# A change to a kernel

A Trainium2 kernel in raw Bass. Each change is traced through the code before it is run; then its result is given, and at the end why.

## The inputs

From the reference program:

~~~python
D_MODEL = 1024
BATCH = 1
SEQ = 256
DEPTH = 2
DEC_BATCH = 8
DEC_SEQ = 8
PAST_LEN = 2048
PAGE_SIZE = 128
N_MEM = 256
D_A = 512
K_A = 31
D_B = 1024
K_B = 4
H_B = 8
BW_B = D_B // H_B
LRU_C = 8.0
D_C = 512
H_C = 4
DH_C = D_C // H_C
N_BRANCH = 3
D_IN = 2 * D_A + 2 * D_B + D_C + N_BRANCH * D_MODEL
SPLITS = (2 * D_A, 2 * D_A + D_B, 2 * D_A + 2 * D_B, 2 * D_A + 2 * D_B + D_C)
D_FF = 2816
N_EXPERTS = 8
TOP_K = 2
D_FF_E = 2816
N_DENSE = (DEPTH + 1) // 2
N_MOE = DEPTH // 2
ALPHA = (2.0 * DEPTH) ** 0.25
BETA = (8.0 * DEPTH) ** -0.25
LN_EPS = 1e-5
kernel_name = 'hybrid_conv_rglru_memxattn_decoder_step'
~~~

The reference program's inputs, by name, type and shape:

~~~text
x_prompt: float32 [1, 256, 1024]
x_sample: float32 [8, 8, 1024]
state_conv_a: float32 [2, 8, 30, 512]
state_conv_b: float32 [2, 8, 3, 1024]
state_rglru: float32 [2, 8, 1024]
cache_mem_k: float32 [2, 8, 256, 4, 128]
cache_mem_v: float32 [2, 8, 256, 4, 128]
mem_prompt: float32 [1, 256, 1024]
w_in: float32 [2, 1024, 6656]
b_in: float32 [2, 6656]
w_conv_a: float32 [2, 31, 512]
b_conv_a: float32 [2, 512]
ln_a_g: float32 [2, 512]
ln_a_b: float32 [2, 512]
w_a_out: float32 [2, 512, 1024]
w_conv_b: float32 [2, 4, 1024]
b_conv_b: float32 [2, 1024]
w_rg_a: float32 [2, 8, 128, 128]
b_rg_a: float32 [2, 1024]
w_rg_x: float32 [2, 8, 128, 128]
b_rg_x: float32 [2, 1024]
lru_lambda: float32 [2, 1024]
w_b_out: float32 [2, 1024, 1024]
w_mem_kv: float32 [2, 1024, 1024]
w_c_out: float32 [2, 512, 1024]
w_mix_out: float32 [2, 1024, 1024]
ln1_g: float32 [2, 1024]
ln1_b: float32 [2, 1024]
w_ff_gate: float32 [1, 1024, 2816]
w_ff_up: float32 [1, 1024, 2816]
w_ff_down: float32 [1, 2816, 1024]
w_router: float32 [1, 1024, 8]
b_router: float32 [1, 8]
w_e_gate: float32 [1, 8, 1024, 2816]
w_e_up: float32 [1, 8, 1024, 2816]
w_e_down: float32 [1, 8, 2816, 1024]
ln2_g: float32 [2, 1024]
ln2_b: float32 [2, 1024]
~~~

## The kernel

This version passes the check below. Parts that the changes do not touch are left out, as marked.

~~~python
from contextlib import ExitStack
import concourse.bass as bass
from concourse import mybir
F32 = mybir.dt.float32
F32R = mybir.dt.float32r
I32 = mybir.dt.int32
U32 = mybir.dt.uint32
ALU = mybir.AluOpType
ACT = mybir.ActivationFunctionType
AX = mybir.AxisListType
P = 128
DEPTH = 2
D = 1024
KT = D // P
SEQ, DEC, DSEQ = 256, 8, 8
NSAMP = DEC * DSEQ
T = SEQ + NSAMP
TOK = [0, 128, T - 128]
DUP = 64
N_MEM = 256
D_A, K_A = 512, 31
D_B, K_B = 1024, 4
D_C, H_C = 512, 4
JA, JB, JC = D_A // P, D_B // P, D_C // P
# ... lines 25 to 33 left out
QSCALE = float(P) ** -0.5
LN_STEPS = len(TOK)
HIST = 1 + JB + 2 + JA
SLOTS = 6
E_SLOTS = 11
SPLITS = 3
AHEAD = 2
UNIT = 1024
# ... lines 42 to 48 stand in the diff
LEN_A = K_A - 1 + SEQ + DEC * SEG_A
LEN_B = K_B - 1 + SEQ + DEC * SEG_B
_c = 0
COL = {}
for _name, _n in (("b_in", D_IN // P), ("w_conv_a", JA * K_A), ("b_conv_a", JA), ("ln_a_g", JA), ("ln_a_b", JA),
# ... lines 54 to 60 left out
NJ = len(CHUNKS)
# ... lines 62 to 66 left out
NPOS = len(POSITIONS)
# ... lines 68 to 70 left out
MID = 3 * len(CHUNKS[0])
# ... lines 72 to 89 left out
ZA_U, ZA_G, ZB, ZG, ZQ, ZM = 0, JA, 2 * JA, 2 * JA + JB, 2 * JA + 2 * JB, 2 * JA + 2 * JB + JC
class Tile:
    def __init__(self, bank, use):
        self.bank, self.use, self.done = bank, use, None
class Plan:
# ... lines 95 to 97 left out
        self.next_bank = 0
        self.uses = [0] * BANKS
        self.unit_done = []
        self.unit_of = {}
        self.split = {}
    def tile(self, *key, bank=None):
        if bank is None:
            bank = self.next_bank
            self.next_bank = (bank + 1) % BANKS
        self.tiles[key] = Tile(bank, self.uses[bank])
        self.uses[bank] += 1
    def step(self, closes=(), unit=None, split=False):
        self.steps += 1
        for key in closes:
            if key not in self.tiles:
                self.tile(*key)
            self.tiles[key].done = self.steps
        if unit is not None:
            self.unit_of[unit] = len(self.unit_done)
            if split:
                self.split[len(self.unit_done)] = len(self.split)
            self.unit_done.append(self.steps)
# ... lines 120 to 127 left out
    def raw_unit(self, *key):
        self.unit_of[key] = len(self.unit_done)
        self.unit_done.append(self.steps)
def make_plan():
    p = Plan()
    for l in range(DEPTH):
        for n in range(2 * JA):
            p.step([(l, "za", n)], (l, "za", n), split=True)
        p.raw_unit(l, "mem", 0)
        p.raw_unit(l, "mem", 1)
        for n in range(JC):
            p.step([(l, "q", n)], (l, "q", n), split=True)
        for n in range(H_C):
            p.step([(l, "k", n)], (l, "k", n), split=True)
        for m in range(2):
# ... lines 143 to 155 stand in the diff
            p.step([(l, "pt", n)])
        for h in range(H_C):
# ... lines 158 to 164 stand in the diff
        for br, y in BRANCHES:
            for n in range(KT):
# ... lines 167 to 172 stand in the diff
                if y == "yb":
                    p.step([(l, y, n)], (l, y, n), split=True)
                elif n % 2 == 0:
                    p.step([(l, y, n)])
                    p.step([(l, y, n + 1)], (l, y, n // 2), split=True)
            if br == 2:
                for n in range(2 * JB):
                    p.step([(l, "rg", n)], (l, "rg", n // JB) if n % JB == JB - 1 else None)
        p.rows(l, "mix", KT)
        for k in range(KT):
            p.step([(l, "xt", k)])
# ... lines 184 to 196 left out
def trunk(nc, x0, x0T, chan, rows, hist, stream, router_w, router_b, experts,
          y, o_a, o_b, o_h, o_k, o_v):
    plan = make_plan()
    n_units = plan.loop_unit
    assert stream.shape[0] == n_units
    with ExitStack() as ctx:
# ... lines 203 to 217 left out
        ring = sb("ring", [P, SLOTS + 2 * SPLITS, UNIT])
        wh = place("wh", [P, SPLITS, UNIT], ring_at + 4 * UNIT * SLOTS, F32R)
        wl = place("wl", [P, SPLITS, UNIT], ring_at + 4 * UNIT * (SLOTS + SPLITS), F32R)
# ... lines 221 to 229 left out
        ones = sb("ones", [P, P])
# ... lines 231 to 235 left out
        stat = sb("stat", [P, 50])
# ... lines 237 to 254 left out
        def cut(n, a=None):
# ... lines 256 to 273 left out
        zb, w_b = blocks_of(v, JB, LEN_B), blocks_of(v, JB, T)
        v, sal = share(JA * T, ("sal", JA, T))
        sg = blocks_of(v, JA, T)
        v, sah = share(JA * T, ("sah", JA, T))
        ca = blocks_of(v, JA, T)
        cb = cut(JB * T, JB)
        v, oTl = share(JC * T, ("oTl", JC, T))
        qT, part = blocks_of(v, JC, T), blocks_of(v, 2, T)
        v = cut(DEC * P + H_C * N_MEM + 2 * D_C)
        qpad = blocks_of(v, DEC, P)
        kT = blocks_of(v[:, DEC * P:], H_C, N_MEM)
# ... lines 285 to 287 left out
        pp, mg = blocks_of(v, 10, N_MEM), blocks_of(v, KT, T)
# ... lines 289 to 349 left out
        slot_full = [sem(f"slot_full{s}") for s in range(SLOTS)]
# ... lines 351 to 363 left out
        evac = [sem(f"evac{b}") for b in range(BANKS)]
# ... lines 365 to 372 left out
        hi_done, lo_done = sem("hi_done"), sem("lo_done")
# ... lines 374 to 390 left out
        conv_a_tap = sem("conv_a_tap")
        negmax = sem("negmax")
        probs = sem("probs")
        dev_ready = sem("dev_ready")
# ... lines 395 to 404 left out
        def tile_of(*key):
            return plan.tiles[key]
        def bank(*key):
            return psum[:, plan.tiles[key].bank, :]
        mem_units = [plan.unit_of[l, "mem", n] for l in range(DEPTH) for n in range(2)]
        def filled(eng, *key):
            eng.wait_ge(mm_done, plan.tiles[key].done)
        def emptied(eng, *key):
            t = plan.tiles[key]
            eng.wait_ge(evac[t.bank], t.use + 1)
        def frees(ins, *key):
            ins.then_inc(evac[plan.tiles[key].bank], 1)
        def take(eng, *key):
            t = plan.tiles[key]
            if t.use:
                eng.wait_ge(evac[t.bank], t.use)
        def weights(eng, *key):
            u = plan.unit_of[key]
            slot_wait(eng, u)
            return ring[:, u % SLOTS, :]
        def slot_wait(eng, u):
            eng.wait_ge(slot_full[u % SLOTS], 16 * (u // SLOTS + 1))
        def parts(eng, *key):
            q = plan.split[plan.unit_of[key]]
            eng.wait_ge(lo_done, q + 1)
            return wh[:, q % SPLITS, :], wl[:, q % SPLITS, :]
        split_steps = [plan.unit_done[u] for u in plan.split]
        def make_hi(act, u):
            q = plan.split[u]
            slot_wait(act, u)
# ... lines 435 to 444 stand in the diff
                    u < sum(done <= step for done in plan.unit_done) + 2 * AHEAD)
        def samp(v):
            return v.rearrange("p (b t) -> p b t", b=DEC)
        def seg_a(j, k, n):
            return ua[:, j, K_A - 1 + SEQ:LEN_A].rearrange("p (b s) -> p b s", b=DEC)[:, :, k:k + n]
        def seg_b(j, k, n):
            return zb[:, j, K_B - 1 + SEQ:LEN_B].rearrange("p (b s) -> p b s", b=DEC)[:, :, k:k + n]
# ... lines 452 to 454 left out
        def ring_place(m):
            r = RING_ROW[SLOT_OF[m % NPOS]]
            return e_ring[:, (n_units + 2 * r) % SLOTS // 2 if r < SLOTS // 2 else r]
# ... lines 458 to 490 left out
        def _(sp):
            for u in range(n_units):
                if u - SLOTS in plan.split:
                    sp.wait_ge(lo_done, plan.split[u - SLOTS] + 1)
                elif u - SLOTS in mem_units:
                    sp.wait_ge(meml_ready, mem_units.index(u - SLOTS) + 1)
                elif u >= SLOTS:
                    sp.wait_ge(mm_done, plan.unit_done[u - SLOTS])
                sp.dma_start(ring[:, u % SLOTS, :], stream[u]).then_inc(slot_full[u % SLOTS], 16)
# ... lines 500 to 503 left out
            for m in range(LOAD_AHEAD):
# ... lines 505 to 507 left out
                elif r < SLOTS // 2:
                    for u in (n_units - SLOTS + 2 * r, n_units - SLOTS + 2 * r + 1):
                        sp.wait_ge(lo_done, plan.split[u] + 1)
# ... lines 511 to 544 left out
        def _(pool):
            pool.dma_start(cb, x0T).then_inc(xt_in, 16)
            pool.dma_start(par[:], chan.rearrange("l p c -> p l c")).then_inc(par_in, 16)
            pool.memset(ones[:], 1.0).then_inc(const_step, 1)
# ... lines 549 to 554 left out
            pool.wait_ge(const_step, 2)
            pool.affine_select(out=ident[:], in_=ident[:], compare_op=ALU.not_equal, fill=1.0, base=0,
# ... lines 557 to 569 stand in the diff
                    .then_inc(hist_in, 16)
# ... lines 571 to 593 stand in the diff
                    emptied(pool, l, "v", n)
                pool.dma_start(o_k[l], kT).then_inc(kv_out, 16)
# ... lines 596 to 598 left out
                for j in range(JA):
                    pool.tensor_copy(tail_a[:, j, 0, :], ua[:, j, SEQ:SEQ + K_A - 1]).then_inc(tails_ready, 1)
# ... lines 601 to 607 stand in the diff
                    pool.wait_ge(tail_b_out, 16 * l)
                    pool.wait_ge(h_out, 16 * l)
                for j in range(JB):
                    pool.tensor_copy(tail_b[:, j, 0, :], zb[:, j, SEQ:SEQ + K_B - 1]).then_inc(tails_ready, 1)
# ... lines 612 to 624 stand in the diff
                    pool.dma_start(brow, router_b.partition_broadcast(P)).then_inc(router_in, 16)
                pool.wait_ge(x_ready, LN_STEPS * (2 * l + 1))
# ... lines 627 to 664 left out
        def _(act):
            def ident_bias(out, in_, bias):
                return act.activation(out, in_, ACT.Identity, bias=bias)
            queue = list(plan.split)
# ... lines 669 to 675 stand in the diff
            split_for(tile_of(0, "za", 0).done)
            act.wait_ge(spl_ask, 1)
# ... lines 678 to 681 left out
            def made(*key):
                split_for(tile_of(*key).done)
                filled(act, *key)
            for l in range(DEPTH):
                for n in range(JA):
# ... lines 687 to 692 left out
                    frees(act.activation(sg[:, n], bank(l, "za", 2 * n + 1)[:, 0:T], ACT.Sigmoid,
                                         bias=col(l, "b_in", ZA_G + n)), l, "za", 2 * n + 1)
                split_for(tile_of(l, "q", 0).done)
                act.wait_ge(hist_ready, HIST * l + 1 + JB + 2)
                for n in range(JC):
# ... lines 698 to 700 left out
                    frees(ident_bias(qT[:, n], bank(l, "q", n)[:, 0:T], b), l, "q", n)
                for n in range(H_C):
                    made(l, "k", n)
                    frees(act.copy(kT[:, n], bank(l, "k", n)[:, 0:N_MEM]), l, "k", n)
                for n in range(2):
                    made(l, "v", n)
                    frees(act.copy(vm[:, n], bank(l, "v", n)), l, "v", n)
                def exponentials(n):
                    key = (l, "ps", n) if n < 8 else (l, "ss", n - 8)
                    split_for(tile_of(*key).done)
# ... lines 711 to 719 stand in the diff
                    b = col(l, "b_in", ZB + n)
                    ident_bias(zb[:, n, K_B - 1:K_B - 1 + SEQ], bank(l, "zb", n)[:, 0:SEQ], b)
# ... lines 722 to 728 stand in the diff
                                         bias=col(l, "b_in", ZG + n)), l, "zg", n)
                for n in range(H_C + 1):
                    made(l, "pt", n)
                    frees(act.copy(pT[:, n], bank(l, "pt", n)), l, "pt", n)
                def gates_of(br, n, before):
                    made(l, "g", br, n)
                    if before:
                        emptied(act, l, before, n)
                    frees(act.activation(gz[:, n], bank(l, "g", br, n)[:, 0:T], ACT.Sigmoid,
                                         bias=col(l, "b_in", ZM + KT * br + n)), l, "g", br, n)
                split_for(tile_of(l, "g", 2, 0).done)
# ... lines 740 to 748 left out
                split_for(tile_of(l, "yc", 1).done)
# ... lines 750 to 753 left out
                split_for(tile_of(l, "yc", 3).done)
# ... lines 755 to 757 left out
                split_for(tile_of(l, "yc", KT - 1).done)
# ... lines 759 to 764 left out
                act.wait_ge(conv_a_tap, K_A * (l + 1))
# ... lines 766 to 783 left out
                split_for(tile_of(l, "ya", 3).done)
# ... lines 785 to 790 left out
                    split_for(tile_of(l, "yb", n).done)
                    act.wait_ge(mg_ready, KT * l + n + 1)
                    act.copy(mgh[:, n], mg[:, n]).then_inc(mgh_ready, 1)
                split_for(tile_of(l, "mix", 0).done)
                layer_norm_std(act, 2 * l)
                if l % 2 == 0:
                    split_for(tile_of(l, "xt", 0).done)
# ... lines 798 to 813 left out
                    split_for(tile_of(l, "down", 0).done)
# ... lines 815 to 895 left out
        def _(dve):
            steps = [0]
            def link(ins):
                steps[0] += 1
                ins.then_inc(dve_step, 1)
                dve.wait_ge(dve_step, steps[0])
            def mac(out, in0, scalar, in1):
                return dve.scalar_tensor_tensor(out=out, in0=in0, scalar=scalar, in1=in1, op0=ALU.mult, op1=ALU.add)
            def over(v, n):
                return v.unsqueeze(1).to_broadcast([P, n, v.shape[-1]])
            def normalise(n, v):
# ... lines 907 to 912 left out
                for m, t in enumerate(TURN):
                    dve.wait_ge(std_ready, 3 * n + m + 1)
# ... lines 915 to 924 stand in the diff
                        dve.wait_ge(xg_ready, 3 * n + t)
                        dve.tensor_tensor(v[:, t - 1, :], v[:, t - 1, :], lnp[:, 1, :], ALU.add)\
                           .then_inc(x_ready, 1)
                dve.wait_ge(x_ready, 3 * (n + 1))
            def turned_lo(l, name, ln, first):
# ... lines 930 to 933 left out
                for k in range(KT):
                    filled(dve, l, name, k)
                    if k >= 3:
                        dve.wait_ge(xtl_ready, first + k - 2)
                    frees(dve.tensor_scalar(xaff[:, k % 3], bank(l, name, k)[:, 0:T], col(l, ln + "_g", k),
# ... lines 939 to 942 left out
            def residual(l, name):
                for t in TURN:
                    for c in range(2):
                        n = 2 * t + c
                        filled(dve, l, name, n)
                        frees(dve.scalar_tensor_tensor(out=x[:, t, 512 * c:512 * c + 512],
                                                       in0=x[:, t, 512 * c:512 * c + 512], scalar=ALPHA,
                                                       in1=bank(l, name, n), op0=ALU.mult, op1=ALU.add), l, name, n)
                for n in range(6):
                    emptied(dve, l, name, n)
            def hidden_lo(f):
# ... lines 954 to 959 stand in the diff
            dve.memset(eps_c[:], EPS).then_inc(eps_ready, 1)
            dve.wait_ge(par_in, 16)
            lam = par[:, :, COL["lam"]:COL["lam"] + JB]
            link(dve.tensor_scalar(lamw[:, 2], lam, -1.0, None, ALU.mult))
            dve.tensor_tensor(lamw[:, 0], lam, lamw[:, 2], ALU.min).then_inc(spl_ask, 1)
            dve.wait_ge(spl_exp, 1)
            link(dve.tensor_scalar(lamw[:, 0], lamw[:, 1], 2.0, None, ALU.add))
            link(dve.reciprocal(lamw[:, 0], lamw[:, 0]))
            link(dve.tensor_tensor(lamw[:, 0], lamw[:, 0], lamw[:, 1], ALU.mult))
            link(dve.tensor_tensor(lamw[:, 3], lamw[:, 0], lamw[:, 0], ALU.mult))
            link(dve.tensor_scalar(lamw[:, 4], lamw[:, 3], 1.0 / 17, 1.0 / 15, ALU.mult, ALU.add))
            for k in (13, 11, 9, 7, 5, 3, 1):
                link(dve.tensor_tensor(lamw[:, 4], lamw[:, 4], lamw[:, 3], ALU.mult))
# ... lines 973 to 979 left out
            for l in range(DEPTH):
                def conv_b(j0):
                    for j in (j0, j0 + 1):
                        emptied(dve, l, "zb", j)
                    for k in range(K_B):
                        for j in (j0, j0 + 1):
                            w = col(l, "w_conv_b", K_B * j + k)
                            for out, in_ in ((cb[:, j, 0:SEQ], zb[:, j, k:k + SEQ]),
                                             (samp(cb[:, j, SEQ:T]), seg_b(j, k, DSEQ))):
                                if k == 0:
                                    ins = dve.tensor_scalar(out, in_, w, col(l, "b_conv_b", j), ALU.mult, ALU.add)
                                else:
                                    ins = mac(out, in_, w, out)
                        if k < K_B - 1:
                            link(ins)
                        else:
                            ins.then_inc(conv_b_done, 1)
                dve.wait_ge(hist_ready, HIST * (l + 1))
                for j in range(JA):
                    if j == 3:
                        for n, u in enumerate(mem_units[2 * l:2 * l + 2]):
                            dve.wait_ge(memh_ready, 2 * l + n + 1)
                            dve.tensor_tensor(meml[:, 4 * n:4 * n + 4].rearrange("p a b -> p (a b)"),
# ... lines 1003 to 1008 stand in the diff
                    z = bank(l, "za", 2 * j)
                    dve.scalar_tensor_tensor(out=ua[:, j, K_A - 1:K_A - 1 + SEQ], in0=z[:, 0:SEQ], scalar=b,
                                             in1=sg[:, j, 0:SEQ], op0=ALU.add, op1=ALU.mult).then_inc(glu_done, 1)
                    dve.wait_ge(glu_done, 2 * (JA * l + j) + 1)
                    dve.scalar_tensor_tensor(out=seg_a(j, K_A - 1, DSEQ), in0=samp(z[:, SEQ:T]), scalar=b,
                                             in1=samp(sg[:, j, SEQ:T]), op0=ALU.add, op1=ALU.mult)\
                       .then_inc(glu_done, 1)
                    dve.wait_ge(glu_done, 2 * (JA * l + j + 1))
                    frees(dve.tensor_scalar(ca[:, j, 0:SEQ], ua[:, j, 0:SEQ], col(l, "w_conv_a", K_A * j),
                                            col(l, "b_conv_a", j), ALU.mult, ALU.add), l, "za", 2 * j)
# ... lines 1019 to 1058 stand in the diff
                dve.wait_ge(lna_norm, l + 1)
                dve.wait_ge(tail_a_out, 16 * (l + 1))
# ... lines 1061 to 1076 stand in the diff
                def add_gated(br, yk, n, done):
                    filled(dve, l, yk, n)
                    emptied(dve, l, "g", br, n)
# ... lines 1080 to 1115 stand in the diff
                    dve.wait_ge(mg_ready, KT * l + n + 1)
# ... lines 1117 to 1140 stand in the diff
                        frees(dve.tensor_tensor(dh[:, f % 2], bank(l, "u", f)[:, 0:T], dlin[:, f % 2], ALU.mult),
                              l, "u", f)
                        emptied(dve, l, "u", f)
# ... lines 1144 to 1153 stand in the diff
            dve.memset(slot[:], -1.0).then_inc(lg_zero, 1)
            dve.memset(rank[:], 0.0)
            dve.memset(ys_b, 0.0)
# ... lines 1157 to 1162 left out
            filled(dve, "logits")
            for t in range(3):
                ins = dve.tensor_tensor(lg[:, t, :], bank("logits")[:, NE * t:NE * t + NE], brow, ALU.add)
            frees(ins, "logits")
# ... lines 1167 to 1241 left out
            def turn(i, big):
                def gate_chunk(j):
# ... lines 1244 to 1248 left out
                    sg = sg_e if big else h_b
# ... lines 1250 to 1313 left out
            for m, t in enumerate(TURN):
# ... lines 1315 to 1319 left out
                mac(x[:, t, :], outs[:, t, 1, :], gates[:, t, 1:2], x[:, t, :]).then_inc(out_first, 1)
# ... lines 1321 to 1324 left out
        def _(pe):
            def product(out, lhs, rhs, k, n, **kw):
                return pe.matmul(out, lhs, rhs, start=(k == 0), stop=(k == n - 1), **kw)
            def step(ins):
                ins.then_inc(mm_done, 1)
# ... lines 1330 to 1365 left out
            for l in range(DEPTH):
# ... lines 1367 to 1371 left out
                for n in range(H_C):
                    blocks((l, "k", n), memh, meml, N_MEM)
                for c in range(4):
                    h, low = parts(pe, l, "v", c)
                    for m in range(2):
                        if c == 0:
                            take(pe, l, "v", m)
# ... lines 1379 to 1382 left out
                            pe.matmul(out, memh[:, k, ms], low[:, cs], start=False, stop=False)
                            ins = pe.matmul(out, meml[:, k, ms], h[:, cs], start=False, stop=(k == KT - 1))
                    step(ins)
# ... lines 1386 to 1396 stand in the diff
                    if b % 4 == 0:
                        take(pe, l, "ss", b // 4)
                    for h in range(H_C):
# ... lines 1400 to 1405 stand in the diff
                    take(pe, l, "pt", n)
                    pe.wait_ge(probs, 10 * l + 2 * n + 2)
                    for m in range(2):
                        for t in range(2):
                            c = 2 * P * m + P * t
                            ins = pe.transpose(bank(l, "pt", n)[:, c:c + P], pp[:, 2 * n + t, P * m:P * m + P],
                                               ident[:])
                    step(ins)
                for n in range(H_C + 1):
                    emptied(pe, l, "pt", n)
                for m in range(2):
                    emptied(pe, l, "v", m)
                def attend(b):
                    w = weights(pe, l, "cv", b).rearrange("p (m c) -> p m c", m=2)
                    if b == 0:
                        for h in range(H_C):
                            take(pe, l, "o", h)
                            for m in range(2):
                                product(bank(l, "o", h)[:, 0:SEQ], vm[:, m, P * h:P * h + P],
                                        pT[:, h, N_MEM * m:N_MEM * m + SEQ], m, 2)
                    for h in range(H_C):
                        for m in range(2):
                            c = 2 * P * m + 32 * b + DSEQ * h
# ... lines 1429 to 1444 stand in the diff
                        for j in range(JA):
                            ins = product(bank(l, "var", 0)[:, 0:T], ones[:], sg[:, j], j, JA)
                        step(ins)
                    if br == 1:
                        pe.wait_ge(hgl_ready, JB * (l + 1))
                        for n in range(KT):
                            blocks((l, "yb", n), hgh, hgl, T)
                        continue
                    if br == 2:
                        for h in range(H_C):
                            emptied(pe, l, "o", h)
# ... lines 1456 to 1529 left out
            def turn(i, big):
# ... lines 1531 to 1571 left out
                def down(f, at, hidden):
# ... lines 1573 to 1603 left out
                with pe.Fori(0, NJ - 2) as j:
                    at, done = i * NPOS + j * MID, i * NJ + j
                    pe.wait_ge(gated_done, done + 1)
                    into("gate", 1, BANK_G, at, lambda: turn_hidden(4, done + 1))
                    if big:
                        pe.wait_ge(idx_done, i + 2)
                        into_b("gate", 1, BANK_X, at)
                        pe.wait_ge(htl_done, done + 1)
# ... lines 1612 to 1614 left out
                    else:
                        pe.wait_ge(htl_done, done + 1)
# ... lines 1617 to 1652 left out
def _mix_units(a, l):
    import numpy as np
    win = _blocks(a["w_in"][l])
    za = np.stack([win[ZA_U:ZA_U + JA], win[ZA_G:ZA_G + JA]], 1).reshape(2 * JA, P, UNIT)
# ... lines 1657 to 1660 left out
    rg = [a[n][l].transpose(1, 0, 2).reshape(1, P, UNIT) for n in ("w_rg_a", "w_rg_x")]
# ... lines 1662 to 1672 left out
def kernel(**inputs):
# ... lines 1674 to 1700 left out
    ca = r["o_a"].reshape(DEPTH, P, JA, 9, K_A - 1).transpose(0, 3, 4, 2, 1).reshape(DEPTH, 9, K_A - 1, D_A)
# ... lines 1702 to 1708 left out
~~~

## The check

Each version is built for the chip and then run in the instruction-level simulator with its race detector on. The run must end, and the outputs must be finite and agree with the reference within bounds. A version can fail by a data race, a semaphore race, a deadlock, NaN or inf, wrong values, a read of memory that it has not written, or a refusal by the build. The simulator fills memory that was never written with NaN and refuses most reads of bytes that still belong to an earlier tile.

## Change 1, to the kernel above

~~~diff
--- before.py
+++ after.py
@@ -42,7 +42,7 @@
 SBUF_FIRST, SBUF_END = 16512, 229344
 BANKS = 8
 TURN = (2, 0, 1)
-MAX_TAPS, PROBS_TAP = {15: range(0, 4), 16: range(4, 8), 21: [8], 26: [9]}, 29
+MEAN_AFTER = 2
 BRANCHES = [(2, "yc"), (0, "ya"), (1, "yb")]
 SEG_A = K_A - 1 + DSEQ
 SEG_B = K_B - 1 + DSEQ
@@ -143,13 +143,12 @@
             p.tile(l, "v", m)
         for c in range(4):
             p.step([(l, "v", m) for m in range(2)] if c == 3 else [], (l, "v", c), split=True)
-        for n in range(8):
-            p.step([(l, "ps", n)])
         for b in range(DEC):
             if b % 4 == 0:
                 p.tile(l, "ss", b // 4)
             p.step([(l, "zb", b)], (l, "zb", b), split=True)
             p.step([(l, "ss", b // 4)] if b % 4 == 3 else [], (l, "ck", b))
+            p.step([(l, "ps", b)])
         for n in range(JB):
             p.step([(l, "zg", n)], (l, "zg", n), split=True)
         for n in range(H_C + 1):
@@ -158,7 +157,6 @@
             p.tile(l, "o", h)
         others = [(p.next_bank + n) % BANKS for n in range(4)]
         p.tile(l, "mean", 0, bank=others[0])
-        p.step([(l, "mean", 0)])
         for n in range(KT):
             p.tile(l, "g", 2, n, bank=others[(n + 1) % 4])
         p.tile(l, "var", 0, bank=others[(KT + 1) % 4])
@@ -167,6 +165,8 @@
                 if br == 2:
                     p.step([(l, "o", h) for h in range(H_C)] if n == DEC - 1 else [], (l, "cv", n))
                 p.step([(l, "g", br, n)], (l, "g", br, n), split=True)
+                if (br, n) == (2, MEAN_AFTER):
+                    p.step([(l, "mean", 0)])
             if br == 2:
                 p.step([(l, "var", 0)])
             for n in range(KT):
@@ -435,10 +435,10 @@
             if q >= SPLITS:
                 act.wait_ge(mm_done, split_steps[q - SPLITS])
             act.copy(wh[:, q % SPLITS, :], ring[:, u % SLOTS, :]).then_inc(hi_done, 1)
-        def make_lo(pool, u):
+        def make_lo(dve, u):
             q = plan.split[u]
-            pool.wait_ge(hi_done, q + 1)
-            pool.tensor_tensor(wl[:, q % SPLITS, :], ring[:, u % SLOTS, :], wh[:, q % SPLITS, :].bitcast(F32),
+            dve.wait_ge(hi_done, q + 1)
+            dve.tensor_tensor(wl[:, q % SPLITS, :], ring[:, u % SLOTS, :], wh[:, q % SPLITS, :].bitcast(F32),
                                ALU.subtract).then_inc(lo_done, 1)
         def near(u, step):
             return (plan.split[u] < sum(done <= step for done in split_steps) + AHEAD and
@@ -557,13 +557,8 @@
                                pattern=[[-1, P]], channel_multiplier=1).then_inc(const_ready, 1)
             pool.affine_select(out=upper[:], in_=ones[:], compare_op=ALU.is_gt, fill=0.0, base=0,
                                pattern=[[1, P]], channel_multiplier=-1).then_inc(const_ready, 1)
-            queue = list(plan.split)
-            def split_for(step):
-                while queue and near(queue[0], step):
-                    make_lo(pool, queue.pop(0))
             for l in range(DEPTH):
                 if l:
-                    split_for(tile_of(l - 1, "xt2", KT - 1).done)
                     pool.wait_ge(xn_ready, LN_STEPS * 2 * l)
                 pool.dma_start(small[:], hist[l, :, JA * DEC * (K_A - 1):]).then_inc(hist_small_in, 16)
                 pool.dma_start(gg_flat[:, 0:JA * DEC * (K_A - 1)], hist[l, :, 0:JA * DEC * (K_A - 1)])\
@@ -571,23 +566,18 @@
                 if l == 0:
                     for t, r0 in enumerate(TOK):
                         pool.dma_start(x[:, t, :], x0[r0:r0 + P]).then_inc(x_in, 16)
-                split_for(tile_of(l, "za", 0).done)
                 pool.memset(zb[:, :, 0:K_B - 1], 0.0).then_inc(hist_ready, 1)
                 pool.wait_ge(hist_small_in, 16 * (l + 1))
                 for j in range(JB):
                     pool.tensor_copy(seg_b(j, 0, K_B - 1), hist_b[:, j]).then_inc(hist_ready, 1)
-                split_for(tile_of(l, "za", 1).done)
                 pool.memset(ua[:, :, 0:K_A - 1], 0.0).then_inc(hist_ready, 1)
                 pool.memset(qpad[:], 0.0).then_inc(hist_ready, 1)
-                split_for(tile_of(l, "za", 2).done)
                 pool.wait_ge(hist_in, 16 * (l + 1))
                 for j in range(JA):
                     pool.tensor_copy(seg_a(j, 0, K_A - 1), hist_a[:, j]).then_inc(hist_ready, 1)
-                split_for(tile_of(l, "za", 4).done)
                 if l:
                     pool.wait_ge(x_ready, LN_STEPS * 2 * l)
                 pool.dma_start(lnp[:], rows[l, 0:2].partition_broadcast(P)).then_inc(ln_in, 16)
-                split_for(tile_of(l, "v", 0).done)
                 for n in range(H_C):
                     emptied(pool, l, "k", n)
                 for n in range(2):
@@ -601,7 +591,6 @@
                     pool.tensor_copy(tail_a[:, j, 1:9, :], seg_a(j, DSEQ, K_A - 1)).then_inc(tails_ready, 1)
                 pool.wait_ge(tails_ready, 2 * (JA + JB) * l + 2 * JA)
                 pool.dma_start(o_a[l], sa_flat[:, 0:JA * 9 * (K_A - 1)]).then_inc(tail_a_out, 16)
-                split_for(tile_of(l, "zg", 0).done)
                 for j in range(JB):
                     emptied(pool, l, "zb", j)
                 if l:
@@ -612,13 +601,11 @@
                     pool.tensor_copy(tail_b[:, j, 1:9, :], seg_b(j, DSEQ, K_B - 1)).then_inc(tails_ready, 1)
                 pool.wait_ge(tails_ready, 2 * (JA + JB) * (l + 1))
                 pool.dma_start(o_b[l], tails[:, 0:216]).then_inc(tail_b_out, 16)
-                split_for(tile_of(l, "yb", KT - 1).done)
                 pool.wait_ge(h_ready, l + 1)
                 pool.tensor_copy(tail_h[:, :, 0:1], cb[:, :, SEQ - 1:SEQ]).then_inc(htail_ready, 1)
                 pool.tensor_copy(tail_h[:, :, 1:9], cb[:, :, SEQ + DSEQ - 1:T:DSEQ]).then_inc(htail_ready, 1)
                 pool.wait_ge(htail_ready, 2 * (l + 1))
                 pool.dma_start(o_h[l], tails[:, 216:288]).then_inc(h_out, 16)
-                split_for(tile_of(l, "g", 3).done if l % 2 == 0 else tile_of(l, "xt", KT - 1).done)
                 if l == DEPTH - 1:
                     pool.wait_ge(xn_ready, LN_STEPS * (2 * l + 1))
                     pool.dma_start(wr[:], router_w).then_inc(router_in, 16)
@@ -669,7 +656,8 @@
             def split_for(step):
                 while queue and near(queue[0], step):
                     make_hi(act, queue.pop(0))
-            make_hi(act, queue.pop(0))
+            for _ in range(SPLITS):
+                make_hi(act, queue.pop(0))
             act.wait_ge(xt_in, 16)
             for k in range(KT):
                 act.copy(xTh[:, k], cb[:, k]).then_inc(xth_ready, 1)
@@ -711,9 +699,9 @@
                     act.wait_ge(negmax, 10 * l + n + 1)
                     frees(act.activation(pp[:, n], bank(*key)[:, 0:N_MEM], ACT.Exp, bias=stat[:, 20 + n:21 + n],
                                          scale=QSCALE, accum_out=stat[:, 30 + n:31 + n]), *key)
-                for n in range(8):
-                    exponentials(n)
                 for n in range(JB):
+                    if n >= 2:
+                        exponentials(n - 2)
                     if n == 6:
                         exponentials(8)
                     made(l, "zb", n)
@@ -722,7 +710,9 @@
                     frees(ident_bias(seg_b(n, K_B - 1, DSEQ), samp(bank(l, "zb", n)[:, SEQ:T]), b), l, "zb", n)
                 act.wait_ge(hist_ready, HIST * (l + 1))
                 for n in range(JB):
-                    if n == 2:
+                    if n < 2:
+                        exponentials(6 + n)
+                    if n == 3:
                         exponentials(9)
                     made(l, "zg", n)
                     frees(act.activation(gg[:, n], bank(l, "zg", n)[:, 0:T], ACT.Gelu_apprx_tanh,
@@ -915,10 +905,12 @@
                     link(dve.reciprocal(mv[:, t, 2:3], mv[:, t, 2:3]))
                     dve.tensor_scalar(v[:, t, :], v[:, t, :], mv[:, t, 0:1], mv[:, t, 2:3],
                                       ALU.subtract, ALU.mult).then_inc(xn_ready, 1)
-            def gain_bias(n, v):
+            def gain_bias(n, v, ahead=()):
                 dve.wait_ge(xn_ready, 3 * (n + 1))
                 dve.wait_ge(ln_in, 16 * (n + 1))
                 for t in range(4):
+                    if t < len(ahead):
+                        split_at(*ahead[t])
                     if t < 3:
                         dve.tensor_tensor(v[:, t, :], v[:, t, :], lnp[:, 0, :], ALU.mult).then_inc(xg_ready, 1)
                     if t:
@@ -954,6 +946,14 @@
                 dve.wait_ge(dhh_ready, f + 1)
                 dve.tensor_tensor(hTl[:, f], dh[:, f % 2], hTh[:, f].bitcast(F32), ALU.subtract)\
                    .then_inc(dhl_ready, 1)
+            queue = list(plan.split)
+            def split_for(step):
+                while queue and near(queue[0], step):
+                    make_lo(dve, queue.pop(0))
+            def split_at(*key):
+                split_for(tile_of(*key).done)
+            for _ in range(SPLITS):
+                make_lo(dve, queue.pop(0))
             for k in range(KT):
                 dve.wait_ge(xth_ready, k + 1)
                 dve.tensor_tensor(xTl[:, k], cb[:, k], xTh[:, k].bitcast(F32), ALU.subtract).then_inc(xtl_ready, 1)
@@ -1003,6 +1003,7 @@
                                               ring[:, u % SLOTS, :],
                                               memh[:, 4 * n:4 * n + 4].rearrange("p a b -> p (a b)").bitcast(F32),
                                               ALU.subtract).then_inc(meml_ready, 1)
+                    split_at(l, "za", 2 * j + 1)
                     filled(dve, l, "za", 2 * j)
                     emptied(dve, l, "za", 2 * j + 1)
                     b = col(l, "b_in", ZA_U + j)
@@ -1019,40 +1020,58 @@
                     ins = dve.tensor_scalar(samp(ca[:, j, SEQ:T]), seg_a(j, 0, DSEQ), col(l, "w_conv_a", K_A * j),
                                             col(l, "b_conv_a", j), ALU.mult, ALU.add)
                 ins.then_inc(conv_a_tap, 1)
-                for k in range(1, K_A):
-                    if k in MAX_TAPS:
-                        for n in MAX_TAPS[k]:
-                            key = (l, "ps", n) if n < 8 else (l, "ss", n - 8)
-                            filled(dve, *key)
-                            link(dve.reduce_max(stat[:, 10 + n:11 + n], bank(*key)[:, 0:N_MEM], AX.X))
-                            dve.tensor_scalar(stat[:, 20 + n:21 + n], stat[:, 10 + n:11 + n], -QSCALE, None,
-                                              ALU.mult).then_inc(negmax, 1)
-                    if k == PROBS_TAP:
-                        for n in range(2, 10):
-                            emptied(dve, *((l, "ps", n) if n < 8 else (l, "ss", n - 8)))
-                        link(dve.reciprocal(stat[:, 40:50], stat[:, 30:40]))
-                        for n in range(10):
-                            dve.tensor_scalar(pp[:, n], pp[:, n], stat[:, 40 + n:41 + n], None, ALU.mult)\
-                               .then_inc(probs, 1)
+                def tap(k):
                     dve.wait_ge(conv_a_tap, K_A * l + k)
                     for j in range(JA):
                         w = col(l, "w_conv_a", K_A * j + k)
                         mac(ca[:, j, 0:SEQ], ua[:, j, k:k + SEQ], w, ca[:, j, 0:SEQ])
                         ins = mac(samp(ca[:, j, SEQ:T]), seg_a(j, k, DSEQ), w, samp(ca[:, j, SEQ:T]))
                     ins.then_inc(conv_a_tap, 1)
-                conv_b(0)
-                conv_b(2)
-                filled(dve, l, "mean", 0)
-                dve.wait_ge(conv_a_tap, K_A * (l + 1))
-                frees(mac(ca[:], over(bank(l, "mean", 0)[:, 0:T], JA), -1.0 / D_A, ca[:]), l, "mean", 0)
-                emptied(dve, l, "mean", 0)
-                dve.tensor_tensor(sg[:], ca[:], ca[:], ALU.mult).then_inc(dev_ready, 1)
-                conv_b(4)
-                conv_b(6)
+                def largest(n):
+                    key = (l, "ps", n) if n < 8 else (l, "ss", n - 8)
+                    filled(dve, *key)
+                    link(dve.reduce_max(stat[:, 10 + n:11 + n], bank(*key)[:, 0:N_MEM], AX.X))
+                    dve.tensor_scalar(stat[:, 20 + n:21 + n], stat[:, 10 + n:11 + n], -QSCALE, None,
+                                      ALU.mult).then_inc(negmax, 1)
+                def probabilities():
+                    for n in range(2, 10):
+                        emptied(dve, *((l, "ps", n) if n < 8 else (l, "ss", n - 8)))
+                    link(dve.reciprocal(stat[:, 40:50], stat[:, 30:40]))
+                    for n in range(10):
+                        dve.tensor_scalar(pp[:, n], pp[:, n], stat[:, 40 + n:41 + n], None, ALU.mult)\
+                           .then_inc(probs, 1)
+                passed = ([(l, "q", n) for n in range(JC)] + [(l, "k", n) for n in range(H_C)] +
+                          [(l, "v", c) for c in range(4)] + [(l, "zb", n) for n in range(JB)] +
+                          [(l, "zg", n) for n in range(JB)])
+                after = {(l, "zb", n + 1): [n] for n in range(JB - 1)}
+                after[l, "zg", 0] = [7]
+                after[l, "zb", 5] = [4, 8]
+                after[l, "zg", 1] = [9]
+                taps = list(range(1, K_A))
+                for key in passed:
+                    split_for(plan.unit_done[plan.unit_of[key]])
+                    for n in after.get(key, ()):
+                        largest(n)
+                    if key == (l, "zg", 5):
+                        probabilities()
+                    tap(taps.pop(0))
+                for k in taps:
+                    tap(k)
+                for n in range(KT):
+                    split_at(l, "g", 2, n)
+                    if n in (0, 1, 5, 6):
+                        conv_b({0: 0, 1: 2, 5: 4, 6: 6}[n])
+                    if n == MEAN_AFTER + 1:
+                        filled(dve, l, "mean", 0)
+                        dve.wait_ge(conv_a_tap, K_A * (l + 1))
+                        frees(mac(ca[:], over(bank(l, "mean", 0)[:, 0:T], JA), -1.0 / D_A, ca[:]), l, "mean", 0)
+                        emptied(dve, l, "mean", 0)
+                        dve.tensor_tensor(sg[:], ca[:], ca[:], ALU.mult).then_inc(dev_ready, 1)
                 for n in range(H_C):
                     dve.wait_ge(oh_ready, H_C * l + n + 1)
                     frees(dve.tensor_tensor(oTl[:, n], bank(l, "o", n)[:, 0:T], oTh[:, n].bitcast(F32),
                                             ALU.subtract), l, "o", n)
+                split_at(l, "yc", 1)
                 emptied(dve, l, "var", 0)
                 link(dve.reciprocal(dev, dev))
                 dve.tensor_tensor(ca[:], ca[:], over(dev, JA), ALU.mult).then_inc(lna_norm, 1)
@@ -1061,16 +1080,19 @@
                 for j in range(JA):
                     dve.tensor_scalar(sa[:, j], ca[:, j], col(l, "ln_a_g", j), col(l, "ln_a_b", j),
                                       ALU.mult, ALU.add).then_inc(sa_lin, 1)
+                split_at(l, "yc", 3)
                 for j in range(JA):
                     dve.wait_ge(sa_lin, JA * l + j + 1)
                     dve.wait_ge(lna_sig, JA * l + j + 1)
                     dve.tensor_tensor(sa[:, j], sa[:, j], sg[:, j], ALU.mult).then_inc(lna_done, 1)
+                split_at(l, "yc", 5)
                 for j in range(JA):
                     dve.wait_ge(sah_ready, JA * l + j + 1)
                     dve.wait_ge(lna_done, JA * l + j + 1)
                     dve.tensor_tensor(sal[:, j], sa[:, j], sah[:, j].bitcast(F32), ALU.subtract)\
                        .then_inc(sal_ready, 1)
                 for n in range(KT):
+                    split_at(l, "yc", n)
                     filled(dve, l, "yc", n)
                     emptied(dve, l, "g", 2, n)
                     frees(dve.tensor_tensor(mg[:, n], bank(l, "yc", n)[:, 0:T], gz[:, n], ALU.mult), l, "yc", n)
@@ -1080,36 +1102,48 @@
                     frees(dve.tensor_tensor(part[:, n % 2], bank(l, yk, n)[:, 0:T], gz[:, n], ALU.mult), l, yk, n)
                     emptied(dve, l, yk, n)
                     dve.tensor_tensor(mg[:, n], mg[:, n], part[:, n % 2], ALU.add).then_inc(done, 1)
+                split_at(l, "rg", 2 * JB - 1)
                 dve.wait_ge(a_ready, JB * (l + 1))
                 link(dve.tensor_tensor(w_b, aa, aa, ALU.mult))
+                for n in range(4):
+                    split_at(l, "g", 0, n)
                 dve.wait_ge(tanh_done, JB * (l + 1))
                 for half in range(2):
                     h = slice(4 * half, 4 * half + 4)
                     ins = dve.scalar_tensor_tensor(out=rr[:, h], in0=w_b[:, h], scalar=1.0, in1=rr[:, h],
                                                    op0=ALU.add, op1=ALU.mult)
                 ins.then_inc(a2_ready, 1)
+                split_at(l, "g", 0, 4)
                 for n in range(JB):
                     emptied(dve, l, "rg", JB + n)
                 link(dve.tensor_tensor(ig, ig, cb, ALU.mult))
+                split_at(l, "g", 0, 5)
                 dve.wait_ge(root_ready, l + 1)
                 link(dve.tensor_tensor(ig, ig, rr, ALU.mult))
                 first = slice(SEQ, T, DSEQ)
                 link(dve.tensor_tensor(h0[:], h0[:], aa[:, :, first], ALU.mult))
                 link(dve.tensor_tensor(ig[:, :, first], ig[:, :, first], h0[:], ALU.add))
+                split_at(l, "g", 0, 6)
                 dve.memset(aa[:, :, first], 0.0)
                 link(dve.memset(aa[:, :, 0:1], 0.0))
                 dve.tensor_tensor_scan(cb.rearrange("p a b -> p (a b)"), aa.rearrange("p a b -> p (a b)"),
                                        ig_flat, 0.0, ALU.mult, ALU.add).then_inc(h_ready, 1)
                 dve.wait_ge(h_ready, l + 1)
+                split_at(l, "g", 0, 7)
                 for n in range(JB):
                     dve.tensor_tensor(gg[:, n], gg[:, n], cb[:, n], ALU.mult).then_inc(hg_ready, 1)
+                split_at(l, "ya", 1)
+                split_at(l, "ya", 3)
                 for n in range(JB):
                     dve.wait_ge(hgh_ready, JB * l + n + 1)
                     dve.wait_ge(hg_ready, JB * l + n + 1)
                     dve.tensor_tensor(hgl[:, n], gg[:, n], hgh[:, n].bitcast(F32), ALU.subtract)\
                        .then_inc(hgl_ready, 1)
                 for n in range(KT):
+                    split_at(l, "ya", n)
                     add_gated(0, "ya", n, mg_part)
+                for n in range(KT):
+                    split_at(l, "g", 1, n)
                 dve.wait_ge(mg_part, KT * (l + 1))
                 def merged_lo(n):
                     dve.wait_ge(mgh_ready, KT * l + n + 1)
@@ -1117,24 +1151,29 @@
                     dve.tensor_tensor(mgl[:, n], mg[:, n], mgh[:, n].bitcast(F32), ALU.subtract)\
                        .then_inc(mgl_ready, 1)
                 for n in range(KT):
+                    split_at(l, "yb", n)
                     add_gated(1, "yb", n, mg_ready)
                     if n:
                         merged_lo(n - 1)
                 merged_lo(KT - 1)
                 if l == 0:
                     dve.wait_ge(x_in, 16 * len(TOK))
+                split_at(l, "mix", 0)
                 residual(l, "mix")
                 dve.wait_ge(kv_out, 32 * (l + 1))
                 dve.wait_ge(h_out, 16 * (l + 1))
                 normalise(2 * l, x)
                 if l % 2 == 0:
+                    split_at(l, "xt", 0)
                     turned_lo(l, "xt", "ln1", KT)
-                    gain_bias(2 * l, x)
+                    gain_bias(2 * l, x, [(l, "g", 0), (l, "g", 1), (l, "u", 0)])
                     for f in range(FT):
+                        split_at(l, "g", f)
                         dve.wait_ge(dsig_ready, f + 1)
                         frees(dve.tensor_tensor(dlin[:, f % 2], bank(l, "g", f)[:, 0:T], dsig[:, f % 2], ALU.mult),
                               l, "g", f)
                         emptied(dve, l, "g", f)
+                        split_at(l, "u", f)
                         filled(dve, l, "u", f)
                         if f >= 2:
                             dve.wait_ge(dhl_ready, f - 1)
@@ -1144,10 +1183,11 @@
                         if f:
                             hidden_lo(f - 1)
                     hidden_lo(FT - 1)
+                    split_at(l, "down", 0)
                     residual(l, "down")
                     normalise(2 * l + 1, x)
                     turned_lo(l, "xt2", "ln2", 2 * KT)
-                    gain_bias(2 * l + 1, x)
+                    gain_bias(2 * l + 1, x, [(l + 1, "za", n) for n in range(3)])
             for k in range(KT):
                 filled(dve, DEPTH - 1, "xt", k)
             gain_bias(2 * DEPTH - 2, x)
@@ -1386,11 +1426,6 @@
                 for n in range(JC):
                     emptied(pe, l, "q", n)
                     emptied(pe, l, "k", n)
-                for n in range(8):
-                    h, t = n // 2, n % 2
-                    take(pe, l, "ps", n)
-                    step(pe.matmul(bank(l, "ps", n)[:, 0:N_MEM], qT[:, h, P * t:P * t + P], kT[:, h],
-                                   start=True, stop=True))
                 for b in range(DEC):
                     blocks((l, "zb", b), xTh, xTl, T)
                     w = weights(pe, l, "ck", b)
@@ -1400,6 +1435,10 @@
                         ins = product(bank(l, "ss", b // 4)[32 * (b % 4):32 * (b % 4) + 32, 0:N_MEM],
                                       qpad[:, b, 32 * h:32 * h + 32], w[:, N_MEM * h:N_MEM * h + N_MEM], h, H_C)
                     step(ins)
+                    h, t = b // 2, b % 2
+                    take(pe, l, "ps", b)
+                    step(pe.matmul(bank(l, "ps", b)[:, 0:N_MEM], qT[:, h, P * t:P * t + P], kT[:, h],
+                                   start=True, stop=True))
                 for n in range(JB):
                     blocks((l, "zg", n), xTh, xTl, T)
                 for n in range(H_C + 1):
@@ -1429,16 +1468,17 @@
                             ins = product(bank(l, "o", h)[:, SEQ + DSEQ * b:SEQ + DSEQ * b + DSEQ],
                                           w[:, m, P * h:P * h + P], pT[:, H_C, c:c + DSEQ], m, 2)
                     step(ins)
-                pe.wait_ge(conv_a_tap, K_A * (l + 1))
-                take(pe, l, "mean", 0)
-                for j in range(JA):
-                    ins = product(bank(l, "mean", 0)[:, 0:T], ones[:], ca[:, j], j, JA)
-                step(ins)
                 for br, yk in BRANCHES:
                     for n in range(KT):
                         if br == 2:
                             attend(n)
                         blocks((l, "g", br, n), xTh, xTl, T)
+                        if (br, n) == (2, MEAN_AFTER):
+                            pe.wait_ge(conv_a_tap, K_A * (l + 1))
+                            take(pe, l, "mean", 0)
+                            for j in range(JA):
+                                ins = product(bank(l, "mean", 0)[:, 0:T], ones[:], ca[:, j], j, JA)
+                            step(ins)
                     if br == 2:
                         pe.wait_ge(dev_ready, l + 1)
                         take(pe, l, "var", 0)
~~~

### Trace

1. The hunks in order.
 - Constants: MAX_TAPS and PROBS_TAP go, MEAN_AFTER = 2 comes.
 - Plan: each "ps" step moves from before the zb/ck loop to the end of each trip b, and "mean" moves behind g(2,2).
 - make_lo moves from Pool to DVE (`wl`, `ring`, `lo_done`).
 - Pool loses its queue and every split_for.
 - ACT makes SPLITS = 3 highs first. exponentials(0..7) spread over the zb and zg loops, and exponentials(9) moves to n == 3 of zg.
 - gain_bias takes `ahead`. DVE gets a queue and many split_at calls.
 - The taps are driven by `passed` and `after`, the maxima are reordered, and conv_b and mean move into the g(2,n) loop.
 - PE: the ps matmul follows ck in each trip, and mean follows g(2,2).

2. make_lo on DVE. Its inputs are `ring` (SBUF) and `wh` as F32, its output is `wl` in SBUF, all legal for the engine. It waits `hi_done, q + 1`. make_hi waited for the ring slot and, for q >= 3, `mm_done, split_steps[q - SPLITS]`, so the old `wl` reads by PE are over as well. SP reloads a split's slot only after lo_done. Moving the engine loses no ordering here.

3. Start-up. ACT makes highs 0, 1, 2 with no mm wait; slots 0 to 2 are filled by SP without a release. DVE makes lows 0, 1, 2, then xTl behind xth_ready. ACT copies xTh after its three highs, waiting only on xt_in. No cycle at the start.

4. Pool without its splits. For l = 1 it still waits `xn_ready, LN_STEPS * 2 * l` = 6, reached by normalise(0) and normalise(1) together, after all conv_b and tap reads of layer 0. emptied(k), emptied(v), emptied(zb) and h_ready remain. Lines 596-598 are left out; nothing printed shows a lost edge.

5. Banks of the new plan, layer 0. `next_bank` starts at 0. za takes 8 tiles in banks 0..7; q takes 0..3; k takes 4..7; v takes 0 and 1; next is 2. The zb loop then runs:
 - b = 0: `p.tile(l, "ss", 0)` bank 2, zb0 bank 3, ps0 bank 4.
 - b = 1: zb1 bank 5, ps1 bank 6.
 - b = 2: zb2 bank 7, ps2 bank 0.
 - b = 3: zb3 bank 1, ss0 closes in its existing bank 2, and ps3 gets bank 2.
 Between the tile() of ss0 and that of ps3 stand exactly eight allocations, ss0 included, so ps3 lands on the bank of ss0 whatever the starting point. Who evacuates ss0 before ps3 is taken?

6. PE at b = 3. It finishes zb3, then ck3 (step 31), then runs `take(pe, l, "ps", b)`. Bank 2 was used by za2, q2 and ss0, so ps3 has use = 3 and PE waits `evac[2] >= 3`. The third increment can come only from frees on (0,"ss",0). That free is in `exponentials(8)`, where key is (l,"ss",0).

7. ACT's order up to exponentials(8):
 - n = 0: zb0. n = 1: zb1.
 - n = 2: exponentials(0), zb2.
 - n = 3: exponentials(1), zb3.
 - n = 4: exponentials(2), then `made(l, "zb", 4)`, which waits for mm_done 33.
 - n = 5: exponentials(3), which needs ps3, step 32.
 - n = 6: exponentials(4), then exponentials(8).
 ps3 is step 32 and zb4 is step 33. PE stands in front of step 32, with mm_done at 31. ACT therefore stops in made(zb4) at n = 4 and never gets to n = 6. PE waits for ACT's ss0 free, and ACT waits for PE's zb4. The cycle depends on no timing.

8. Could DVE break it? DVE frees no ps or ss bank; `largest` only reads and raises negmax. It serves n = 0 at zb1, 1 at zb2 and so on, and largest(8) comes at zb5. Nothing else increments evac[2] for ss0. The cycle stands.

9. Does the layout before the change explain why this was safe there? ps0..7 took banks 2..7, 0, 1 before ss0, and after ss0 (bank 2) only zb0..3 came before ss1, which took bank 7. ps3 never stood behind ss0. The new interleaving doubles the tiles per trip, while exponentials(8) still comes at n == 6.

10. negmax counts. exponentials(n) waits `negmax, 10 * l + n + 1`, so exponentials(8) waits for 9. DVE's maxima now go 0,1,2,3 (zb1..zb4), 4,8 (zb5), 5 (zb6), 6 (zb7), 7 (zg0), 9 (zg1). The ninth increment is largest(7), behind the splits for zg0. ACT at n = 6 has made highs only through made(zb5): split index < 26 + 2 = 28, so up to 27. DVE's split_for(zb6) has 27 splits done, so it admits q < 29. q = 28 is unit 38, and with 35 units done 38 < 39 holds. DVE waits for hi_done 29, which ACT would issue only after exponentials(8). A second cycle, reached only if the first were absent.

11. Mean. PE waits `conv_a_tap, K_A * (l + 1)` after g(2,2). `passed` has 4+4+4+8+8 = 28 keys and `taps` has 30 entries; the last two run before the g loop. DVE issues conv_b(0) at n = 0 and conv_b(2) at n = 1, then waits for mean at n = 3 after split_at(g,2,3). The count closes: 31 taps.

12. Weighing. The dataflow of the low halves and of mean holds. The ss0/ps3 bank reuse stops PE in the first layer at b = 3 on every schedule, with ACT stuck in made(zb4), and the negmax order gives a second cycle behind it. Nothing printed shows a race before that point. The forecast is a hang in layer 0.

Verdict before the run: it deadlocks (chance of passing: 3 in 100).

### Result

The version deadlocked.

~~~text
DeadlockException: Deadlock detected!
simulate(): machine quiescent with 25 timeline(s) still parked — deadlock:
  core 0 I-1585: parked on SemWait { wait: SyncWait { sync_type: semaphore, id: 145, ant_name: Some("evac4"), wait_mode: sem_ge_imm, wait_value: Some(4), wait_reg: None }, receive_overhead_ns: 8 }
  core 0 I-174: parked on SemWait { wait: SyncWait { sync_type: semaphore, id: 140, ant_name: Some("mm_done"), wait_mode: sem_ge_imm, wait_value: Some(34), wait_reg: None }, receive_overhead_ns: 0 }
  core 0 I-1903: parked on SemWait { wait: SyncWait { sync_type: semaphore, id: 140, ant_name: Some("mm_done"), wait_mode: sem_ge_imm, wait_value: Some(33), wait_reg: None }, receive_overhead_ns: 8 }
  core 0 I-4177: parked on SemWait { wait: SyncWait { sync_type: semaphore, id: 140, ant_name: Some("mm_done"), wait_mode: sem_ge_imm, wait_value: Some(32), wait_reg: None }, receive_overhead_ns: 7 }
[cut]
~~~

## Trying a fix

Steps 5 to 7 found it. mm_done 33 is ACT's zb4 wait, 32 DVE's ps3, 34 SP's ck4; evac4 >= 4 is zb4's release, awaited by Pool. PE's line is cut. ps7 meets ss1 alike; step 10's negmax counts need DVE's new order.

~~~diff
--- before.py
+++ after.py
@@ -149,7 +149,10 @@
             p.step([(l, "zb", b)], (l, "zb", b), split=True)
             p.step([(l, "ss", b // 4)] if b % 4 == 3 else [], (l, "ck", b))
+            if b % 4 == 3:
+                p.next_bank = (p.next_bank + 1) % BANKS
             p.step([(l, "ps", b)])
         for n in range(JB):
             p.step([(l, "zg", n)], (l, "zg", n), split=True)
+        p.next_bank = (p.next_bank - 2) % BANKS
         for n in range(H_C + 1):
             p.step([(l, "pt", n)])
@@ -697,5 +700,5 @@
                     key = (l, "ps", n) if n < 8 else (l, "ss", n - 8)
                     split_for(tile_of(*key).done)
-                    act.wait_ge(negmax, 10 * l + n + 1)
+                    act.wait_ge(negmax, 10 * l + (0, 1, 2, 3, 4, 6, 7, 8, 5, 9)[n] + 1)
                     frees(act.activation(pp[:, n], bank(*key)[:, 0:N_MEM], ACT.Exp, bias=stat[:, 20 + n:21 + n],
                                          scale=QSCALE, accum_out=stat[:, 30 + n:31 + n]), *key)
~~~

In layer 0, ps3 takes bank 3 and ps7 bank 5; ss0's bank returns at ps6 and ss1's at zg6, after their exponentials. The negmax ranks match both engines' order 0-4, 8, 5, 6, 7, 9. Stepping back two banks behind zg restores the later layout. Per-bank use counts shift, and left-out ACT lines may hold a later hang or race, so passing is likelier than not. Chance of passing: 66 in 100.

The patched version passed the check.

The run confirms that the patched version ends and passes. It was not run on a chip. The patch cures the fault: no score tile waits any longer for a release that stands behind its own or a later matmul, and every new position of "ps" and the maxima is kept. The printed lines show a little overlap given up: `pt0` and `pt1` now take the banks of `zg6` and `zg7`. The two skips, the step back behind "zg" and the negmax ranks ran only together, so none is proven alone.

## Why change 1 failed

The deciding rule comes from the code: a wait deadlocks when the one increment that can meet it stands, in the evacuating engine's order, behind a later step of the waiter. Before the change the maxima were also raised in index order, so `n + 1` named the right one. The Trainium skill's page Debugging Trainium Hangs lists unsatisfiable semaphore waits as a cause of hangs, so a chip would hang too (not run).

The trace in hindsight. The trace's forecast of a hang in layer 0 was right. Steps 5 to 7 decided it, and they hold. Step 10's second cycle recounts correctly but was not run by itself; in the patched version `exponentials(8)` waits for the sixth negmax instead of the ninth. In the failing version `exponentials(5)` waited for six increments, the sixth being `largest(8)`, yet that was no further fault, since the wait of `exponentials(8)` for nine came first in ACT's order. Once that wait is lowered, `exponentials(5)` needs seven, which the patched version gives it. For the patched version, the pass settles what step 4 left open at lines 596-598 and step 11's order of mean, as far as the check reaches.

To carry over. When matmul steps are interleaved in a plan that hands out PSUM banks round robin, recount which earlier tile each new tile waits for, and check that its evacuation does not wait, directly or through another engine, for the new tile's matmul or a later one. When a shared counter's increments are reordered, recount every wait by position.
